# A change to a kernel

A Trainium2 kernel in Tile. Each change is traced through the code before it is run; then its result is given, and at the end why.

## The inputs

From the reference program:

~~~python
D_MODEL = 2048
BATCH = 1
SEQ = 256
DEPTH = 1
MIX_WIDTH = D_MODEL
POOL_WIDTH = MIX_WIDTH // 2
RWKV_WIDTH = MIX_WIDTH - POOL_WIDTH
POOL_WINDOWS = (2, 4, 8, 16)
N_POOL_GROUPS = len(POOL_WINDOWS)
POOL_GROUP = POOL_WIDTH // N_POOL_GROUPS
HEAD_SIZE = 64
N_RWKV_HEADS = RWKV_WIDTH // HEAD_SIZE
D_DECAY_LORA = 64
D_AAA_LORA = 64
D_MV_LORA = 32
D_GATE_LORA = 160
D_FF = 4 * D_MODEL
D_PLE = 256
NORM_EPS = 1e-6
GN_EPS = 64e-5
SHIFT_WIDTH = 3 * RWKV_WIDTH + D_DECAY_LORA + D_AAA_LORA + D_GATE_LORA
IN_WIDTH = POOL_WIDTH + SHIFT_WIDTH
kernel_name = "hymba_pool_rwkv7_hybrid"
_drawn_inputs = setup_inputs
def setup_inputs(seed: int = 0) -> dict:
    key = jax.random.key(seed)
    ks = iter(jax.random.split(key, 40))
    f32 = jnp.float32
    def nrm(shape, scale):
        return jax.random.normal(next(ks), shape, f32) * scale
    def unif(shape, lo, hi):
        return jax.random.uniform(next(ks), shape, f32, minval=lo, maxval=hi)
    L, Lm1, D, R = DEPTH, DEPTH - 1, D_MODEL, RWKV_WIDTH
    return {
        "x": nrm((BATCH, SEQ, D), 1.0),
        "p": nrm((DEPTH, BATCH, SEQ, D_PLE), 1.0),
        "attn_norm": 1.0 + nrm((L, D), 0.02),
        "w_in": nrm((L, D, IN_WIDTH), D ** -0.5),
        "mu_shift": unif((L, SHIFT_WIDTH), 0.0, 1.0),
        "w_vres_dn": nrm((Lm1, D, D_MV_LORA), D ** -0.5),
        "mu_vres": unif((Lm1, D_MV_LORA), 0.0, 1.0),
        "v0": nrm((Lm1, R), 0.5),
        "v_up": nrm((Lm1, D_MV_LORA, R), D_MV_LORA ** -0.5),
        "pool_w": nrm((L, N_POOL_GROUPS, POOL_GROUP, POOL_GROUP), POOL_GROUP ** -0.5),
        "pool_scale": 0.5 + nrm((L, POOL_WIDTH), 0.1),
        "w0": unif((L, R), -4.0, 1.0),
        "w_up": nrm((L, D_DECAY_LORA, R), D_DECAY_LORA ** -0.5),
        "a0": nrm((L, R), 0.3),
        "a_up": nrm((L, D_AAA_LORA, R), D_AAA_LORA ** -0.5),
        "g_up": nrm((L, D_GATE_LORA, R), D_GATE_LORA ** -0.5),
        "k_k": 0.85 + nrm((L, R), 0.05),
        "k_a": 1.0 + nrm((L, R), 0.05),
        "r_k": nrm((L, N_RWKV_HEADS, HEAD_SIZE), 0.1),
        "gn_g": 1.0 + nrm((L, R), 0.02),
        "gn_b": nrm((L, R), 0.02),
        "w_out": nrm((L, MIX_WIDTH, D), MIX_WIDTH ** -0.5),
        "mlp_norm": 1.0 + nrm((L, D), 0.02),
        "w_ffn_up": nrm((L, D, D_FF), D ** -0.5),
        "w_ffn_down": nrm((L, D_FF, D), D_FF ** -0.5),
        "ple_norm": 1.0 + nrm((L, D), 0.02),
        "w_ple_gate": nrm((L, D, D), D ** -0.5),
        "w_ple_proj": nrm((L, D_PLE, D), D_PLE ** -0.5),
        "final_norm": 1.0 + nrm((D,), 0.02),
    }
def setup_inputs(seed=0):
    import zlib
    import numpy as np
    out = dict(_drawn_inputs(seed))
    spreads = {}
    factors = {'attn_norm': 3.654,
     'k_k': 47.686,
     'k_a': 2.773,
     'gn_g': 155.484,
     'gn_b': 165.842,
     'mlp_norm': 10.407,
     'ple_norm': 200.0,
     'final_norm': 20.332,
     'p': 8.0,
     'pool_scale': 6.216,
     'w_ple_gate': 8.0,
     'w_ple_proj': 8.0}
    for name, (base, spread) in spreads.items():
        noise = np.random.default_rng([zlib.crc32(name.encode()), seed]).standard_normal(out[name].shape)
        drawn = base * np.exp(spread * noise) if base else spread * noise
        out[name] = __import__('jax').numpy.asarray(drawn.astype(out[name].dtype))
    for name, factor in factors.items():
        out[name] = (out[name] * factor).astype(out[name].dtype)
    return out
~~~

## The kernel

This version passes the check below. Parts that the changes do not touch are left out, as marked.

~~~python
import math
from contextlib import ExitStack
import concourse.bass as bass
import concourse.tile as tile
from concourse import mybir
from concourse._compat import with_exitstack
from concourse.masks import make_identity, make_upper_triangular
F32 = mybir.dt.float32
F32R = mybir.dt.float32r
AF = mybir.ActivationFunctionType
ALU = mybir.AluOpType
AX = mybir.AxisListType
PSUM = bass.MemoryType.PSUM
T = 256
D = 2048
NK = D // 128
# ... lines 17 to 53 left out
):
    nc = tc.nc
    const = ctx.enter_context(tc.tile_pool(name="const", bufs=1))
    wp = ctx.enter_context(tc.tile_pool(name="wp", bufs=3))
# ... lines 58 to 63 left out
    def rw_bank(name):
        return psr.tile([128, 512], F32, tag="rw", name=name)
# ... lines 66 to 71 left out
    def col(name, j):
        o = PARAM_COLS[name] + j
        return par_sb[:, o : o + 1]
# ... lines 75 to 80 left out
    ident = const.tile([128, 128], F32, name="ident")
    make_identity(nc, ident)
    ones = const.tile([128, 128], F32, name="ones")
    nc.vector.memset(ones, 1.0)
# ... lines 85 to 104 left out
    for g, win in enumerate(WINDOWS):
# ... lines 106 to 108 left out
    def make_bands():
        for g, win in enumerate(WINDOWS):
# ... lines 111 to 114 left out
            nc.vector.tensor_tensor(w1, w0[:, 0:128], ident, op=ALU.subtract)
            nc.vector.tensor_tensor(w0[:, 0:16], w0[:, 0:16], edge[:, g], op=ALU.mult)
            nc.vector.tensor_tensor(w0[:, 0:128], w0[:, 0:128], ident, op=ALU.subtract)
    m0, m1 = PARAM_COLS["mu_r"], PARAM_COLS["mu_wag"] + 3
    omu = const.tile([128, m1 - m0], F32, name="omu")
    oka = const.tile([128, 8], F32, name="oka")
    def derived():
        ka0 = PARAM_COLS["k_a"]
        nc.vector.tensor_scalar(omu, par_sb[:, m0:m1], -1.0, 1.0, op0=ALU.mult, op1=ALU.add)
        nc.vector.tensor_scalar(oka, par_sb[:, ka0 : ka0 + 8], -1.0, 1.0, op0=ALU.mult, op1=ALU.add)
        nc.vector.scalar_tensor_tensor(cen, jsum, -1.0 / 64.0, ident, op0=ALU.mult, op1=ALU.add)
    def load_raw(src, n, name):
        raw = wp.tile([128, 1024], F32, tag="raw", name=f"raw_{name}")
        nc.sync.dma_start(raw[:, 0:n], src)
        return raw
    def split_w(raw, name):
        wh = wp.tile([128, 1024], F32R, tag="wh", name=f"wh_{name}")
        wl = wp.tile([128, 1024], F32R, tag="wl", name=f"wl_{name}")
        with tc.high_priority(20000):
            for a in range(2):
                nc.scalar.activation(wh[:, a * 512 : (a + 1) * 512], raw[:, a * 512 : (a + 1) * 512], AF.Copy)
            nc.vector.tensor_tensor(wl, raw, wh.bitcast(F32), op=ALU.subtract)
        return [(t_h, t_l) for t_h, t_l in zip((wh[:, 0:512], wh[:, 512:1024]), (wl[:, 0:512], wl[:, 512:1024]))]
    def split_sb(h_ap, l_ap, src_ap):
        nc.scalar.activation(h_ap, src_ap, AF.Copy)
        nc.vector.tensor_tensor(l_ap, src_ap, h_ap.bitcast(F32), op=ALU.subtract)
    def prod_cols(banks, tiles, wh, wl, ah, al, first, last, ct0=0):
        for ct, c0 in enumerate(tiles, ct0):
            o = banks[ct // 2][:, (ct % 2) * T : (ct % 2 + 1) * T]
            w_h, w_l = wh[:, c0 : c0 + 128], wl[:, c0 : c0 + 128]
            nc.tensor.matmul(o, w_h, ah, start=first and ct % 2 == 0, stop=False, skip_group_check=True)
            nc.tensor.matmul(o, w_h, al, start=False, stop=False, skip_group_check=True)
            nc.tensor.matmul(o, w_l, ah, start=False, stop=last, skip_group_check=True)
    def prod_toks(banks, wh, wl, ah, al, first, last, tts=(0, 1), n=512):
        for tt in tts:
            a_h, a_l = ah[:, tt * 128 : (tt + 1) * 128], al[:, tt * 128 : (tt + 1) * 128]
            o = banks[tt][:, 0:n]
            nc.tensor.matmul(o, a_h, wh[:, 0:n], start=first, stop=False)
            nc.tensor.matmul(o, a_h, wl[:, 0:n], start=False, stop=False)
            nc.tensor.matmul(o, a_l, wh[:, 0:n], start=False, stop=last)
    def gemm_cols(src, acts, name, consume, hooks=()):
        banks = [mm_bank(f"{name}_b{i}") for i in range(2)]
        nkp = src.shape[0]
        hooks = dict(hooks)
        for kp in range(nkp):
# ... lines 160 to 171 stand in the diff
        kps = list(range(src.shape[0])) if kps is None else kps
        hooks = dict(hooks)
        for i, kp in enumerate(kps):
# ... lines 175 to 187 stand in the diff
    def pace(us):
        if beside:
            beside[2] += us
            while beside and beside[2] >= beside[1]:
                beside[2] -= beside[1]
                if next(beside[0], beside) is beside:
                    beside.clear()
    def advance():
        try:
            us = next(queue[0])
            pace(us)
            return us
        except StopIteration:
            queue.pop(0)
            return 0.0
    def fill(us):
        while us > 0 and queue:
            us -= advance()
    def finish(gen):
        while any(g is gen for g in queue):
            advance()
    def queued(gen):
        queue.append(gen)
        return gen
    def run(gen):
        for _ in gen:
            pass
    def a8(slot, name, dt=F32):
        return act.tile([128, 2048], dt, tag=f"a{slot}", name=name)
    def rms_stat(srcs, name):
        s4 = const.tile([128, 2, 2], F32, tag="s4", bufs=2, name=f"s4_{name}")
        for tt in range(2):
            for hf in range(2):
                junk = fp.tile([128, 1024], F32, tag="junk", bufs=1, name=f"junk_{name}{tt}{hf}")
                nc.scalar.activation(
                    junk, srcs[tt][:, hf * 1024 : (hf + 1) * 1024], AF.Square, accum_out=s4[:, tt, hf : hf + 1]
                )
        ss = const.tile([128, 2], F32, tag="ss", bufs=2, name=f"ss_{name}")
        nc.vector.tensor_tensor(ss, s4[:, :, 0], s4[:, :, 1], op=ALU.add)
        return ss
    def rms_inv(ss, name):
        rs = const.tile([128, 2], F32, tag="rs", bufs=2, name=f"rs_{name}")
        nc.scalar.activation(rs, ss, AF.Sqrt, bias=eps_n, scale=1.0 / D)
        nc.vector.reciprocal(rs, rs)
        return rs
    hT_h = [a8(2 + i, f"hTh{i}", F32R) for i in range(2)]
    hT_l = [a8(4 + i, f"hTl{i}", F32R) for i in range(2)]
    def hT(k):
        o = (k % 8) * T
        return hT_h[k // 8][:, o : o + T], hT_l[k // 8][:, o : o + T]
    rp = rctx.enter_context(tc.tile_pool(name="rp", bufs=1))
    def e4(tag):
        return rp.tile([128, 4, T], F32, tag=tag, name=f"{tag}_t")
    hsel_f = rp.tile([8, 512], F32, tag="BKt", name="hsel_f")
# ... lines 242 to 246 left out
    def flat(t_):
        return t_.rearrange("p a t -> p (a t)")
    def shift_evac(dst, src, mu_ap, omu_ap):
        nc.scalar.activation(dst, src, AF.Copy, scale=omu_ap)
        nc.vector.scalar_tensor_tensor(
            dst[:, 1:T], src[:, 0 : T - 1], mu_ap, dst[:, 1:T], op0=ALU.mult, op1=ALU.add
        )
    wag_banks = [mm_bank(f"wag_b{i}") for i in range(2)]
    xq = [rp.tile([128, 2, 4, T], F32, tag="AR", bufs=2, name=f"xq{i}") for i in range(2)]
    sbank = rw_bank("sbank")
    def xt(k):
        return xq[k // 8][:, k // 4 % 2, k % 4]
    def load_xT(k0, n):
        nc.sync.dma_start(xq[k0 // 8][:, k0 // 4 % 2, k0 % 4 : k0 % 4 + n], xT[:, k0 : k0 + n, :])
    def squares(q):
        sq = rp.tile([128, 4, T], F32, tag=f"q{q}", name=f"sqx{q}")
        nc.scalar.activation(sq, xq[q // 2][:, q % 2], AF.Square)
        nc.vector.tensor_tensor(sq[:, 0:2], sq[:, 0:2], sq[:, 2:4], op=ALU.add)
        nc.vector.tensor_tensor(sq[:, 0], sq[:, 0], sq[:, 1], op=ALU.add)
        return sq
    wag_rows = {}
    def load_wag(tag, k0, n):
        wr = rp.tile([128, n, 288], F32, tag=tag, name=f"wag{k0}")
        nc.sync.dma_start(wr, w_wag[:, k0 : k0 + n, :])
        wag_rows.update({k0 + i: wr[:, i] for i in range(n)})
    halves_tags = [("tA", "tB"), ("tC", "tD")]
    def wag_prod(k0, n):
        th, tl = halves_tags[0]
        halves_tags.reverse()
        wh, wl = (rp.tile([128, n, 288], F32R, tag=tg, name=f"wag{hl}{k0}") for tg, hl in ((th, "h"), (tl, "l")))
        for i in range(n):
            k = k0 + i
            nc.scalar.activation(hT(k)[0], xt(k), AF.Copy, scale=col("attn_norm", k))
            nc.scalar.activation(wh[:, i], wag_rows[k], AF.Copy)
        for i in range(n):
            k = k0 + i
            h, l = hT(k)
            nc.vector.tensor_tensor(wl[:, i], wag_rows[k], wh[:, i].bitcast(F32), op=ALU.subtract)
            nc.vector.scalar_tensor_tensor(l, xt(k), col("attn_norm", k), h.bitcast(F32), op0=ALU.mult, op1=ALU.subtract)
        for i in range(n):
            k = k0 + i
            prod_toks(wag_banks, wh[:, i], wl[:, i], *hT(k), k == 0, k == NK - 1, n=288)
    sums = []
    def head():
        load_xT(0, 1)
# ... lines 292 to 303 stand in the diff
        load_xT(8, 4)
        fill(2.7)
        sums.append(squares(0))
        wag_prod(6, 2)
        load_wag("BKt", 10, 3)
        load_xT(12, 4)
        wag_prod(8, 2)
        fill(2.7)
# ... lines 312 to 325 stand in the diff
                nc.tensor.matmul(
                    sbank[:, tt : tt + 1], sums[q][:, 0, tt * 128 : (tt + 1) * 128], ones[:, 0:1],
                    start=i == 0 and tt == 0, stop=i == 1, skip_group_check=True,
                )
    rs1 = const.tile([128, 2], F32, tag="rs", bufs=2, name="rs_n1")
    s_bc = rp.tile([128, T], F32, tag="sbc", name="s_bc")
    def head_norm():
        dgs = rp.tile([128, 2, 128], F32, tag="gu", name="dgs")
        nc.scalar.activation(rs1, sbank[:, 0:2], AF.Sqrt, bias=eps_n, scale=1.0 / D)
        nc.vector.reciprocal(rs1, rs1)
        for tt in range(2):
            nc.vector.tensor_scalar_mul(dgs[:, tt], ident, rs1[:, tt : tt + 1])
        fill(1.4)
        s_ps = rw_bank("s_ps")[:, 0:T]
        for tt in range(2):
            nc.tensor.matmul(s_ps[:, tt * 128 : (tt + 1) * 128], ones, dgs[:, tt], start=True, stop=True)
        nc.scalar.activation(s_bc, s_ps, AF.Copy)
    zf = const.tile([128, 3, T], F32, name="zf")
    zwa, zg, zg2 = zf[:, 0], zf[:, 1], zf[0:64, 2]
    def wag_out():
        wagS = rp.tile([128, 576], F32, tag="SC", bufs=2, name="wagS")
        for tt in range(2):
            nc.scalar.activation(wagS[:, tt * 288 : (tt + 1) * 288], wag_banks[tt][:, 0:288], AF.Copy, scale=rs1[:, tt : tt + 1])
        tb, tb2 = rw_bank("wagT"), rw_bank("wagT2")
        for tt in range(2):
            c0 = tt * 288
            for i in range(2):
                nc.tensor.transpose(tb[:, i * T + tt * 128 : i * T + (tt + 1) * 128], wagS[:, c0 + i * 128 : c0 + (i + 1) * 128], ident)
            nc.tensor.transpose(tb2[0:32, tt * 128 : (tt + 1) * 128], wagS[:, c0 + 256 : c0 + 288], ident)
        mw = PARAM_COLS["mu_wag"]
        for i, (nm, src, pn) in enumerate((("zwa", tb[:, 0:T], 128), ("zg", tb[:, T : 2 * T], 128), ("zg2", tb2[0:32, 0:T], 32))):
            dst = zf[0:pn, i, :]
            shift_evac(dst, src, col("mu_wag", i)[0:pn], omu[0:pn, mw - m0 + i : mw - m0 + i + 1])
            if i == 0:
                nc.scalar.activation(dst[0:64], dst[0:64], AF.Tanh)
            else:
                nc.scalar.activation(dst, dst, AF.Sigmoid)
        nc.scalar.activation(zf[32:64, 2, :], zf[0:32, 2, :], AF.Copy)
    def z_product(i, tag, mu_name, gi, hooks=()):
        box = []
        def consume(banks):
            dst = e4(tag)
            for bank in banks:
                b3 = bank.rearrange("p (a t) -> p a t", a=2)
                with tc.high_priority(30000):
                    nc.vector.tensor_tensor(b3, b3, s_bc.unsqueeze(1).to_broadcast([128, 2, T]), op=ALU.mult)
            for p in range(4):
                c = PARAM_COLS[mu_name] - m0 + 4 * gi + p
                with tc.high_priority(30000):
                    shift_evac(dst[:, p, :], banks[p // 2][:, p % 2 * T : (p % 2 + 1) * T], col(mu_name, 4 * gi + p), omu[:, c : c + 1])
            box.append(dst)
        return box, queued(gemm_cols(w_in[i + gi], hT, f"{tag}{gi}", consume, hooks))
    def pair_tile(tag, name, **kw):
        t_ = rp.tile([128, 2, 512], F32R, tag=tag, name=name, **kw)
        return t_[:, 0, :], t_[:, 1, :]
    def block_sum(src, name, consume):
        s = flat(src)
        for hf in range(2):
            b = rw_bank("bsum")
            nc.tensor.matmul(b, jsum, s[:, hf * 512 : (hf + 1) * 512], start=True, stop=True)
            consume(hf, b)
    def prod3(o, lh, ll, rh, rl, first=True, last=True):
        nc.tensor.matmul(o, lh, rh, start=first, stop=False, skip_group_check=True)
        nc.tensor.matmul(o, lh, rl, start=False, stop=False, skip_group_check=True)
        nc.tensor.matmul(o, ll, rh, start=False, stop=last, skip_group_check=True)
    ybuf = a8(1, "ybuf")
    def yb(gi, i):
        if gi == 0:
            return ybuf[:, i * 1024 : (i + 1) * 1024].rearrange("p (a t) -> p a t", a=4)
        return e4(("tF", "tC")[i])
    def rwkv_lora(gi):
        raw = rp.tile([128, 512], F32, tag="tF", name=f"wa{gi}")
        nc.sync.dma_start(raw, wa_up[:, gi * 512 : (gi + 1) * 512])
        st = {}
        sg, aa = e4("tA"), e4("tD")
        for half in range(2):
            if half:
                fill(0.7)
            bw, ba = rw_bank("lw"), rw_bank("la")
            for bk, r in ((bw, slice(0, 64)), (ba, slice(64, 128))):
                for j in range(2):
                    pc_ = slice((half * 2 + j) * 128, (half * 2 + j + 1) * 128)
                    nc.tensor.matmul(bk[:, j * T : (j + 1) * T], raw[r, pc_], zwa[r], start=j == 0, stop=True, skip_group_check=True)
            for j in range(2):
                p = half * 2 + j
                nc.scalar.activation(sg[:, p, :], bw[:, j * T : (j + 1) * T], AF.Sigmoid, bias=col("w0", 4 * gi + p))
                nc.scalar.activation(aa[:, p, :], ba[:, j * T : (j + 1) * T], AF.Sigmoid, bias=col("a0", 4 * gi + p))
        cs = e4("tB")
        for p in range(4):
            nc.vector.tensor_tensor_scan(cs[:, p, :], rmask, sg[:, p, :], 0.0, op0=ALU.mult, op1=ALU.add)
        P, EI = e4("tA"), e4("tC")
        nc.scalar.activation(P, cs, AF.Exp, scale=-WDEC)
        nc.scalar.activation(EI, cs, AF.Exp, scale=WDEC)
        pc = rp.tile([128, 4, 4], F32, tag="pc", bufs=2, name=f"pc{gi}")
# ... lines 420 to 422 left out
    def rwkv_k(gi, st, zk):
        P, EI, aa = st["P"], st["EI"], st["aa"]
        sq, kkn, k2 = e4("tF"), e4("tB"), e4("tE")
        with tc.high_priority(30000):
            for p in range(4):
                nc.scalar.activation(sq[:, p, :], zk[:, p, :], AF.Square, scale=col("k_k", 4 * gi + p))
        nc.scalar.activation(warm, sq[:, 3, 0:1], AF.Sqrt)
        fill(5.4)
        nb = rw_bank("kkn")
        for hf in range(2):
            h = flat(sq)[:, hf * 512 : (hf + 1) * 512]
            for j in range(2):
                for tt in range(2):
                    o = tt * 8 + (2 * hf + j) * 2
                    ts_ = slice(j * T + tt * 128, j * T + (tt + 1) * 128)
                    first = hf == 0 and j == 0 and tt == 0
                    nc.tensor.matmul(nb[:, o : o + 2], h[:, ts_], jhead, start=first, stop=True, skip_group_check=True)
        rn = rp.tile([128, 16], F32, tag="rn", name=f"rn{gi}")
        with tc.high_priority(30000):
# ... lines 442 to 444 left out
        fill(3.2)
        nb = rw_bank("rnT")
        for tt in range(2):
            nc.tensor.transpose(nb[0:8, tt * 128 : (tt + 1) * 128], rn[:, tt * 8 : tt * 8 + 8], ident)
        rnh, rnl = (t_[0:8, 0:T] for t_ in pair_tile("tE", f"rnp{gi}"))
        with tc.high_priority(30000):
            split_sb(rnh, rnl, nb[0:8, 0:T])
        fill(1.8)
        for half in range(2):
            b = rw_bank("rnb")
            for j in range(2):
                p = half * 2 + j
                o = b[:, j * T : (j + 1) * T]
                nc.tensor.matmul(o, hsel[:, p * 128 : (p + 1) * 128], rnh, start=j == 0, stop=False, skip_group_check=True)
                nc.tensor.matmul(o, hsel[:, p * 128 : (p + 1) * 128], rnl, start=False, stop=True, skip_group_check=True)
            for j in range(2):
                p = half * 2 + j
                with tc.high_priority(30000):
                    nc.vector.scalar_tensor_tensor(
                        kkn[:, p, :], zk[:, p, :], col("k_k", 4 * gi + p), b[:, j * T : (j + 1) * T], op0=ALU.mult, op1=ALU.mult
# ... lines 465 to 469 left out
        nc.vector.tensor_tensor(k2, k2, zk, op=ALU.mult)
        AR = rp.tile([128, 4, 4, 2, 64], F32, tag="AR", bufs=2, name=f"AR{gi}")
# ... lines 472 to 485 left out
    def rwkv_r(gi, st, zr):
        P, AR, k2 = st["P"], st["AR"], st["k2"]
        nc.vector.tensor_tensor(
            AR.rearrange("p a c i t -> p (a c) i t")[:, :, 1, :],
            zr.rearrange("p a (c t) -> p (a c) t", t=64),
            P.rearrange("p a (c t) -> p (a c) t", t=64),
            op=ALU.mult,
        )
        rk = yb(gi, 0)
        for p in range(4):
            nc.vector.scalar_tensor_tensor(
                rk[:, p, :], zr[:, p, :], col("r_k", 4 * gi + p), k2[:, p, :], op0=ALU.mult, op1=ALU.mult
            )
        st["rk"] = rk
    def rwkv_scores(gi, st, cs=(0, 1, 2, 3)):
        AR, BK = st["AR"], st["BK"]
# ... lines 502 to 537 left out
    def inverse(gi, st):
# ... lines 539 to 541 left out
        AT, X, tmp = (
            rp.tile([96, 32, 32], F32, tag=tg, name=f"{nm}{gi}") for nm, tg in zip(("AT", "X", "tmp"), tags)
# ... lines 544 to 555 left out
        for k in range(31):
            n, m = k + 1, 31 - k
            t_ = tmp.rearrange("u j t -> u (j t)")[:, 0 : n * m].rearrange("u (j t) -> u j t", t=m)
# ... lines 559 to 599 left out
    def rwkv_values(gi, st, zv):
        uvs = [rp.tile([128, 2, 8, 64], F32, tag=f"q{i}", name=f"UV{gi}_{i}") for i in range(2)]
        UV = [uvs[c // 2][:, c % 2] for c in range(4)]
        for tt in range(2):
            b = rw_bank("vt")
            for p in range(4):
                nc.tensor.matmul(b[:, p * 128 : (p + 1) * 128], zv[:, p, tt * 128 : (tt + 1) * 128], cen, start=True, stop=True)
            for i in range(2):
                with tc.high_priority(30000):
                    nc.scalar.activation(flat3(UV[2 * tt + i])[64:128], b[i * 64 : (i + 1) * 64, :], AF.Copy)
        bon = st["rk"]
        bf, vf = flat(bon), flat(zv)
        block_sum(
            st["rk"], f"rk{gi}",
            lambda hf, b: nc.vector.tensor_tensor(
                bf[:, hf * 512 : (hf + 1) * 512], b, vf[:, hf * 512 : (hf + 1) * 512], op=ALU.mult
            ),
        )
        st["UV"] = UV
    def rwkv_core(gi, st):
# ... lines 620 to 644 left out
        for c in range(4):
# ... lines 646 to 675 left out
            if c < 3:
# ... lines 677 to 682 left out
                add = sb[:, 0:256].rearrange("j (p i) -> j p i", i=64)
# ... lines 684 to 711 left out
    def group_norm(gi, tt, ysb):
        with tc.high_priority(25000):
# ... lines 714 to 716 left out
            nc.vector.tensor_reduce(vs, sq, axis=AX.X, op=ALU.add)
            nc.scalar.activation(vs, vs, AF.Sqrt, bias=eps_g, scale=1.0 / 64.0)
            nc.vector.reciprocal(vs, vs)
            nc.vector.tensor_tensor(ysb, ysb, vs.unsqueeze(2).to_broadcast([128, 8, 64]), op=ALU.mult)
        return ysb
    def group_out(gi, tt, ysb, YT):
        b = rw_bank("yt")
        for p in range(4):
            nc.tensor.transpose(b[:, p * 128 : (p + 1) * 128], flat3(ysb)[:, p * 128 : (p + 1) * 128], ident)
        for p in range(4):
            nc.scalar.activation(
                YT[:, p, tt * 128 : (tt + 1) * 128], b[:, p * 128 : (p + 1) * 128], AF.Identity,
                scale=col("gn_g", 4 * gi + p), bias=col("gn_b", 4 * gi + p),
            )
    def rwkv_out(gi, YT, bon, mg):
        raw = rp.tile([128, 768], F32, tag="gu", name=f"gu{gi}")
        nc.sync.dma_start(raw[:, 0:512], g_up[0:128, gi * 512 : (gi + 1) * 512])
        for half in range(2):
            c0 = gi * 512 + half * 256
            nc.sync.dma_start(raw[half * 32 : half * 32 + 32, 512:768], g_up[128:160, c0 : c0 + 256])
        yf = flat(YT)
        banks = [rw_bank("gt") for half in range(2)]
        for p in range(4):
            o = banks[p // 2][:, p % 2 * T : (p % 2 + 1) * T]
            nc.tensor.matmul(o, raw[:, p * 128 : (p + 1) * 128], zg, start=p % 2 == 0, stop=False, skip_group_check=True)
        for j in range(2):
            for half in range(2):
                r = slice(half * 32, half * 32 + 32)
                nc.tensor.matmul(
                    banks[half][:, j * T : (j + 1) * T], raw[r, 512 + j * 128 : 640 + j * 128], zg2[r],
                    start=False, stop=True, skip_group_check=True,
                )
        for half in range(2):
            hs = slice(half * 512, (half + 1) * 512)
            nc.vector.tensor_tensor(yf[:, hs], yf[:, hs], flat(bon)[:, hs], op=ALU.add)
            nc.vector.tensor_tensor(yf[:, hs], yf[:, hs], banks[half], op=ALU.mult)
            split_sb(mg[:, hs], mg[:, 1024 + half * 512 : 1536 + half * 512], yf[:, hs])
    def pool_in(i, banks):
        zt = rp.tile([128, 2, 512], F32, tag="zr" if i else "zk", name=f"zt{i}")
        with tc.high_priority(30000):
            for tt in range(2):
                nc.scalar.activation(zt[:, tt], banks[tt], AF.Copy, scale=rs1[:, tt : tt + 1])
        return zt
    def pool_chunk(i, zt):
        ds_ = []
        for wi in range(2):
            fill(1.6)
            g = 2 * i + wi
            bank = mm_bank(f"pd{g}")
            for ct in range(2):
                c = slice(wi * 256 + ct * 128, wi * 256 + ct * 128 + 128)
                nc.tensor.matmul(
                    bank[:, ct * T : ct * T + 144], zt[:, 0, c], wband[:, g, 0:144],
                    start=ct == 0, stop=False, skip_group_check=True,
                )
                nc.tensor.matmul(
                    bank[:, ct * T + 128 : ct * T + T], zt[:, 1, c], wband[:, g, 144:272],
                    start=False, stop=True, skip_group_check=True,
                )
            dh, dl = pair_tile((("tA", "tC"), ("tA", "tD"))[i][wi], f"d{g}")
            split_sb(dh, dl, bank)
            ds_.append([t_.rearrange("p (a t) -> p a t", a=2) for t_ in (dh, dl)])
        return ds_
    def pool_weights(i):
        praw = load_raw(pool_w[i].rearrange("p w k n -> p (w k n)"), 1024, f"pw{i}")
        t_ = rp.tile([128, 2, 2, 512], F32R, tag="AR", bufs=2, name=f"pws{i}")
        for wi in range(2):
            split_sb(t_[:, wi, 0], t_[:, wi, 1], praw[:, wi * 512 : (wi + 1) * 512])
        return [(t_[:, wi, 0], t_[:, wi, 1]) for wi in range(2)]
    def pool_mix(i, ds_, pws):
        mp = a8(1 + i, f"mp{i}", F32R)
        with tc.high_priority(30000):
            for wi in range(2):
                wh, wl = pws[wi]
                g = 2 * i + wi
                dh, dl = ds_[wi]
                bank = mm_bank(f"pm{g}")
                for k in range(2):
                    prod_cols([bank], (k * 256, k * 256 + 128), wh, wl, dh[:, k, :], dl[:, k, :], k == 0, k == 1)
                for ct in range(2):
                    j = 2 * wi + ct
                    src = bank[:, ct * T : (ct + 1) * T]
                    h_ap = mp[:, j * T : (j + 1) * T]
                    nc.scalar.activation(h_ap, src, AF.Copy, scale=col("pool_scale", 2 * g + ct))
                    nc.vector.scalar_tensor_tensor(
                        mp[:, 1024 + j * T : 1024 + (j + 1) * T], src, col("pool_scale", 2 * g + ct), h_ap.bitcast(F32),
                        op0=ALU.mult, op1=ALU.subtract,
                    )
        return mp
    zk0, p_zk0 = z_product(4, "zk", "mu_k", 0)
    zr0, p_zr0 = z_product(2, "zr", "mu_r", 0)
    zv0, p_zv0 = z_product(6, "zv", "mu_v", 0)
    zk1, p_zk1 = z_product(4, "zk", "mu_k", 1)
    zr1, p_zr1 = z_product(2, "zr", "mu_r", 1)
    pool = []
    p_zp0 = queued(gemm_toks(w_in[0], hT, "zp0", lambda banks: pool.append(pool_in(0, banks))))
    zv1, p_zv1 = z_product(6, "zv", "mu_v", 1)
    p_zp1 = queued(gemm_toks(w_in[1], hT, "zp1", lambda banks: pool.append(pool_in(1, banks))))
    head()
    head_norm()
    wag_out()
    early.close()
    fill(4.0)
    st0 = rwkv_lora(0)
    finish(p_zk0)
    rwkv_k(0, st0, zk0[0])
    finish(p_zr0)
    rwkv_r(0, st0, zr0[0])
    fill(7.0)
    rwkv_scores(0, st0)
    beside += [inverse(0, st0), 1.65, 0.0]
    rwkv_sources(0, st0)
    finish(p_zv0)
    st1 = rwkv_lora(1)
    finish(p_zk1)
    rwkv_k(1, st1, zk1[0])
    finish(p_zr1)
    rwkv_r(1, st1, zr1[0])
    run(beside.pop(0) if beside else ())
    beside.clear()
    rwkv_values(0, st0, zv0[0])
    make_bands()
    fill(7.0)
    rwkv_scores(1, st1)
    fill(1.4)
    rwkv_merge(0, st0)
    beside += [inverse(1, st1), 0.95, 0.0]
    fill(2.4)
    core0 = rwkv_core(0, st0)
    mg0 = a8(0, "mg0", F32R)
    rwkv_out(0, *rwkv_norm1(0, *core0), mg0)
    rwkv_sources(1, st1)
    finish(p_zp0)
    ds0 = pool_chunk(0, pool[0])
    pws0 = pool_weights(0)
    finish(p_zv1)
    fill(4.0)
    mixes = [pool_mix(0, ds0, pws0), None]
    run(beside.pop(0) if beside else ())
    beside.clear()
    rwkv_merge(1, st1)
    rwkv_values(1, st1, zv1[0])
    xr = [a8(3 + tt, f"x{tt}") for tt in range(2)]
    for tt in range(2):
        nc.sync.dma_start(xr[tt], x[tt * 128 : (tt + 1) * 128, :])
    def mix(k):
        m, j = mixes[k // 4], k % 4
        return m[:, j * T : (j + 1) * T], m[:, 1024 + j * T : 1024 + (j + 1) * T]
    def residual(banks, n):
        for tt in range(2):
            xs = xr[tt][:, n * 512 : (n + 1) * 512]
            with tc.high_priority(30000):
                nc.vector.tensor_tensor(xs, banks[tt], xs, op=ALU.add)
    mixes += [mg0]
    o_a = [
        queued(gemm_toks(w_out[n], mix, f"o{n}a", lambda banks, n=n: residual(banks, n), (4, 5, 0, 1))) for n in range(4)
    ]
    fill(1.5)
    core1 = rwkv_core(1, st1)
    finish(p_zp1)
    pws1 = pool_weights(1)
    core1 = rwkv_norm1(1, *core1)
    ds1 = pool_chunk(1, pool[1])
    mg1 = a8(5, "mg1", F32R)
    rwkv_out(1, *core1, mg1)
    fill(4.0)
    mixes[1] = pool_mix(1, ds1, pws1)
    mixes += [mg1]
    for g_ in o_a:
        finish(g_)
    order.close()
    rctx.close()
    fp = ctx.enter_context(tc.tile_pool(name="fp", bufs=1))
# ... lines 890 to 892 left out
    def gemm_wide(src, acts, name, consume):
        for half in range(2):
            bank = wide_bank(f"{name}_w{half}")
            for kq in range(4):
                raw = load_raw(src[half, kq].rearrange("p a n -> p (a n)"), 1024, f"{name}{half}_{kq}")
                for a, (wh, wl) in enumerate(split_w(raw, f"{name}{half}_{kq}")):
                    for b in range(2):
                        k = kq * 4 + 2 * a + b
                        hl = acts(k)
                        cs = [slice(b * 256 + ct * 128, b * 256 + ct * 128 + 128) for ct in range(2)]
                        for ct in range(2):
                            nc.tensor.matmul(
                                bank[:, ct, :].rearrange("p (s t) -> p s t", s=2), wh[:, cs[ct]], hl,
                                start=k == 0, stop=False, skip_group_check=True,
                            )
                        for ct in range(2):
                            nc.tensor.matmul(
                                bank[:, ct, 0:T], wl[:, cs[ct]], hl[:, 0, :], start=False, stop=k == 15, skip_group_check=True
                            )
            consume(half, bank)
    def transposed(name):
        hl = fp.tile([128, 2, NK, T], F32R, tag="h2", name=name)
        h, l = hl[:, 0], hl[:, 1]
        def part(norm, n):
            for j2 in range(2 * n, 2 * n + 2):
                if j2 % 2 == 0:
                    b = wide_bank(f"{name}t")
                for jj in range(2):
                    j = 2 * j2 + jj
                    for tt in range(2):
                        nc.tensor.transpose(
                            b[:, j2 % 2, jj * T + tt * 128 : jj * T + (tt + 1) * 128], xr[tt][:, j * 128 : (j + 1) * 128], ident
                        )
                for jj in range(2):
                    j = 2 * j2 + jj
                    src = b[:, j2 % 2, jj * T : (jj + 1) * T]
                    nc.scalar.activation(h[:, j, :], src, AF.Copy, scale=col(norm, j))
                    nc.vector.scalar_tensor_tensor(
                        l[:, j, :], src, col(norm, j), h[:, j, :].bitcast(F32), op0=ALU.mult, op1=ALU.subtract
                    )
        return part, lambda k: hl[:, :, k, :]
    h2_part, h2 = transposed("h2")
    for n in range(4):
        run(gemm_toks(w_out[n], mix, f"o{n}", lambda banks: residual(banks, n), (6, 7, 2, 3)))
        h2_part("mlp_norm", n)
    s2 = const.tile([128, 2], F32, name="s2sq")
    def inv_ms():
        ss2 = rms_stat(xr, "n2")
        nc.vector.tensor_scalar(s2, ss2, 1.0 / D, NORM_EPS, op0=ALU.mult, op1=ALU.add)
# ... lines 942 to 944 left out
    def keep():
        kp = len(kept)
        raw = fp.tile([128, 1024], F32, tag="graw", bufs=2, name=f"graw{kp}")
        nc.sync.dma_start(raw, w_gate[3, kp].rearrange("p a n -> p (a n)"))
        w = fp.tile([128, 2048], F32R, tag="y", bufs=8, name=f"gk{kp}")
        wh, wl = w[:, 0:1024], w[:, 1024:2048]
        for a in range(2):
            nc.scalar.activation(wh[:, a * 512 : (a + 1) * 512], raw[:, a * 512 : (a + 1) * 512], AF.Copy)
        nc.vector.tensor_tensor(wl, raw, wh.bitcast(F32), op=ALU.subtract)
# ... lines 954 to 956 left out
    def activation_sums(box, kp, r):
# ... lines 958 to 961 left out
        t_ = fp.tile([128, 1024], F32, tag="junk", bufs=1, name=f"s{kp}")
# ... lines 963 to 969 left out
    def down_sweep(hf, pair, ys, sboxes, hooks=(), between=None, seven=SEVEN):
        nm = f"d{hf}{pair}"
        hooks = dict(hooks)
        b2, b4, b3, bx = (mm_bank(f"{nm}_b{i}") for i in range(4))
# ... lines 974 to 976 left out
        banks = {"2": b2, "3": b3, "4": b4, "x": bx, "1": b1, "5": b5, "6": b6, "7": b7}
        for kp in range(16):
# ... lines 979 to 985 left out
        def prod(n, a_, w_):
            first, last = left[n] == todo[n], left[n] == 1
# ... lines 988 to 992 left out
        def halves_of(src, name, own=False):
            pool, kw = (fp, dict(bufs=2)) if own else (wp, {})
            wh = pool.tile([128, 1024], F32R, tag="graw" if own else "wh", name=f"wh_{name}", **kw)
            wl = pool.tile([128, 1024], F32R, tag="graw" if own else "wl", name=f"wl_{name}", **kw)
# ... lines 997 to 1004 left out
        def add(tt, c, src):
            nc.vector.scalar_tensor_tensor(xs(tt, c), src, s2[:, tt : tt + 1], xs(tt, c), op0=ALU.mult, op1=ALU.add)
        for q, kp in enumerate((0, 2, 1, 4, 3, *range(5, 16)) if pair else range(16)):
# ... lines 1008 to 1012 left out
            if kp in seven:
# ... lines 1014 to 1016 left out
                t_ = a8(1, f"t{nm}_{kp}")
# ... lines 1018 to 1052 left out
        for n, tt, c in (("2", 0, 0), ("4", 1, 0), ("3", 0, 1), ("x", 1, 1)):
# ... lines 1054 to 1100 left out
    def gated(tt, n0, n, slot, src, last=False):
# ... lines 1102 to 1104 left out
        nc.scalar.activation(gt, src, AF.Sigmoid, scale=rs3[:, tt : tt + 1])
# ... lines 1106 to 1116 left out
    def kept_product(tt, c0, n, name):
        bank = mm_bank(name)
        o, ts_ = bank[:, 0:n], slice(tt * 128, (tt + 1) * 128)
        for k in range(NK):
            hl = h3(k)
            a_h, a_l = hl[:, 0, ts_], hl[:, 1, ts_]
            wh, wl = (w[:, c0 : c0 + n] for w in kept[k // 2][k % 2])
# ... lines 1124 to 1148 left out
def _layout(i):
# ... lines 1150 to 1155 left out
    def halves(w):
# ... lines 1157 to 1163 left out
    w_in = a["w_in"][0]
# ... lines 1165 to 1193 left out
def kernel(**inputs):
# ... lines 1195 to 1201 left out
    for name, v in _layout(inputs).items():
        v = _np.ascontiguousarray(v)
        arrays[f"in_{name}_dram"] = v
        args.append(nc.dram_tensor(f"in_{name}_dram", v.shape, _mybir.dt.from_np(v.dtype), kind="ExternalInput").ap())
    args.append(nc.dram_tensor("out_0_dram", (T, D), _mybir.dt.float32, kind="ExternalOutput").ap())
# ... lines 1207 to 1210 left out
~~~

## The check

Each version is built for the chip and then run in the instruction-level simulator with its race detector on. The run must end, and the outputs must be finite and agree with the reference within bounds. A version can fail by a data race, a semaphore race, a deadlock, NaN or inf, wrong values, a read of memory that it has not written, or a refusal by the build. The simulator fills memory that was never written with NaN and refuses most reads of bytes that still belong to an earlier tile. Tile gives a tile its slot at its first write; tiles of one tag take their slots in the order in which the code first writes them, while other ready work may be reordered; a deadlock over slots is found when the kernel is built.

## Change 1, to the kernel above

~~~diff
--- before.py
+++ after.py
@@ -160,12 +160,21 @@
             if kp in hooks:
                 hooks[kp]()
             raw = load_raw(src[kp].rearrange("p a n -> p (a n)"), 1024, f"{name}_{kp}")
-            for a, (wh, wl) in enumerate(split_w(raw, f"{name}_{kp}")):
-                k = kp * 2 + a
-                ah, al = acts(k)
-                for ct in range(4):
-                    prod_cols(banks[ct // 2 : ct // 2 + 1], (ct * 128,), wh, wl, ah, al, k == 0, k == 2 * nkp - 1, ct % 2)
-                    yield 0.36
+            halves = split_w(raw, f"{name}_{kp}")
+            for part in range(2):
+                for a in range(2):
+                    k = kp * 2 + a
+                    ah, al = acts(k)
+                    for ct in range(4):
+                        o = banks[ct // 2][:, (ct % 2) * T : (ct % 2 + 1) * T]
+                        w_ = halves[a][part][:, ct * 128 : (ct + 1) * 128]
+                        if part:
+                            nc.tensor.matmul(o, w_, ah, start=False, stop=k == 2 * nkp - 1, skip_group_check=True)
+                            yield 0.12
+                        else:
+                            nc.tensor.matmul(o, w_, ah, start=k == 0 and ct % 2 == 0, stop=False, skip_group_check=True)
+                            nc.tensor.matmul(o, w_, al, start=False, stop=False, skip_group_check=True)
+                            yield 0.24
         consume(banks)
     def gemm_toks(src, acts, name, consume, kps=None, hooks=()):
         banks = [mm_bank(f"{name}_b{i}") for i in range(2)]
@@ -175,13 +184,22 @@
             if kp in hooks:
                 hooks[kp]()
             raw = load_raw(src[kp].rearrange("p a n -> p (a n)"), 1024, f"{name}_{kp}")
-            for a, (wh, wl) in enumerate(split_w(raw, f"{name}_{kp}")):
-                k = kp * 2 + a
-                a_ = acts(k)
-                ah, al = a_ if isinstance(a_, tuple) else (a_[:, 0, :], a_[:, 1, :])
-                for tt in range(2):
-                    prod_toks(banks, wh, wl, ah, al, i + a == 0, i == len(kps) - 1 and a == 1, (tt,))
-                    yield 0.68
+            halves = split_w(raw, f"{name}_{kp}")
+            for part in range(2):
+                for a in range(2):
+                    k = kp * 2 + a
+                    a_ = acts(k)
+                    ah, al = a_ if isinstance(a_, tuple) else (a_[:, 0, :], a_[:, 1, :])
+                    for tt in range(2):
+                        ts_ = slice(tt * 128, (tt + 1) * 128)
+                        if part:
+                            last = i == len(kps) - 1 and a == 1
+                            nc.tensor.matmul(banks[tt], ah[:, ts_], halves[a][1], start=False, stop=last)
+                            yield 0.23
+                        else:
+                            nc.tensor.matmul(banks[tt], ah[:, ts_], halves[a][0], start=i + a == 0, stop=False)
+                            nc.tensor.matmul(banks[tt], al[:, ts_], halves[a][0], start=False, stop=False)
+                            yield 0.45
         consume(banks)
     queue = []
     beside = []
@@ -292,12 +310,14 @@
         load_wag("tE", 0, 1)
         load_xT(1, 1)
         load_wag("tF", 1, 1)
+        wag_prod(0, 1)
+        wag_prod(1, 1)
+        fill(0.3)
         load_xT(2, 2)
         load_wag("zr", 2, 2)
+        fill(2.4)
         load_xT(4, 4)
         load_wag("zv", 4, 3)
-        wag_prod(0, 1)
-        wag_prod(1, 1)
         wag_prod(2, 2)
         wag_prod(4, 2)
         load_wag("BK", 7, 3)
@@ -312,14 +332,14 @@
         sums.append(squares(1))
         load_wag("tE", 13, 3)
         wag_prod(10, 2)
-        wag_prod(12, 2)
         nc.vector.tensor_tensor(sums[1][:, 0], sums[1][:, 0], sums[0][:, 0], op=ALU.add)
         fill(2.7)
+        wag_prod(12, 2)
         sums.append(squares(2))
         wag_prod(14, 2)
         sums.append(squares(3))
         nc.vector.tensor_tensor(sums[3][:, 0], sums[3][:, 0], sums[2][:, 0], op=ALU.add)
-        fill(4.1)
+        fill(2.7)
         derived()
         for tt in range(2):
             for i, q in enumerate((1, 3)):
~~~

### Trace

1. The hunks in order.
   - `gemm_cols`: one load and split per `kp`. All eight `wh` steps (two matmuls, `yield 0.24`) now come first, then eight `wl` steps (one matmul, `yield 0.12`). Touches the two mm banks, tags `raw`/`wh`/`wl`, and `acts(k)`.
   - `gemm_toks`: the same reorder, with yields 0.45 and 0.23, over full 512-column banks.
   - `head`, first part: `wag_prod(0, 1)` and `wag_prod(1, 1)` move up. `fill(0.3)` comes before `load_xT(2, 2)`, and `fill(2.4)` comes after `load_wag("zr", 2, 2)` but before `wag_prod(2, 2)`.
   - `head`, second part: `wag_prod(12, 2)` moves behind `fill(2.7)`, and the last fill goes from 4.1 to 2.7.

2. `gemm_cols` flags. At `kp=0`, part 0, a=0, ct=0 has `start=k == 0 and ct % 2 == 0`, true on bank 0. ct=1 has start false on bank 0, ct=2 is true on bank 1, and ct=3 is false. Each bank gets one start, and it is the first matmul there. The Trainium skill's PSUM page says first_mm clears the bits of the whole 2 KiB bank, so the ct=1 columns are found clear and overwritten, and the ct=0 columns are not cleared again. Later steps accumulate. At `kp=7`, k=15 and part 1, stop is true. Per k the products are wh·ah, wh·al and wl·ah, the same three terms as `prod_cols`. This closes.

3. `gemm_toks` flags. `banks[tt]` is 512 fp32, one bank. Start is true at i=0, a=0, part 0, the first matmul of each bank. The terms are ah·wh, al·wh and ah·wl. The old set was a_h·wh, a_h·wl and a_l·wh, so the sum is the same. `ah[:, ts_]` holds for both the tuple and the 3-D form. Stop falls at a=1, part 1. This closes.

4. Weight slots: does holding `halves` for both a need more slots? `split_w` already wrote one 1024-wide `wh` and one `wl` for both a, and `wp` has bufs=3. No new tile and no new tag appears. This closes.

5. What does a fill in `head` run? Before `head()` the queue holds `p_zk0` first, a `gemm_cols(w_in[4], hT, ...)`. `beside` is still empty, so `pace` does nothing. `hooks` is empty. `fill` loops `while us > 0 and queue: us -= advance()`. Nothing in `fill` knows which hT blocks exist, so only the amounts in `head` keep the GEMM behind `wag_prod`.

6. Who writes hT? `wag_prod(k0, n)` writes `hT(k)[0]` with `nc.scalar.activation(hT(k)[0], xt(k), ...)` and the low part with `scalar_tensor_tensor(l, ...)`. After `wag_prod(0, 1)` and `wag_prod(1, 1)`, only k=0 and k=1 are written: columns 0..511 of `hT_h[0]` and `hT_l[0]`. `kp=0` of the GEMM reads exactly k=0,1. `kp=1` reads k=2,3, columns 512..1023, which `wag_prod(2, 2)` writes after `fill(2.4)`.

7. `fill(0.3)`: 0.3 − 0.24 = 0.06, still positive, then −0.18. Two steps run, (a=0, ct=0) and (a=0, ct=1), reading hT(0) only. Both are written. This closes.

8. `fill(2.4)`: what remains in `kp=0` is six steps of 0.24 and eight of 0.12, 1.44 + 0.96 = 2.40. The budget equals the remainder on paper. Does the loop condition `us > 0` come out false after the fourteenth step? That depends on double rounding, so it is worked out.

9. Unit u = 2^-55, the spacing of doubles in [0.125, 0.25). The double of 0.24 is N = 0x1EB851EB851EB8 units. The double of 0.12 is exactly N/2. The double of 2.4 is 0x13333333333333 times 16u, and this equals 10N exactly. Without rounding the result would be exactly zero.
   - First subtraction: 10N − N = 9N, about 2.16, in [2, 4) where the grid is 16u. N ends in hex 8, so 9N is 8 modulo 16, a tie. In 16u units it is 0x13333333333333 − 0x1EB851EB851EB.8, whose low digits are 0x333 − 0x1EB.8 = 0x147.8. Ties go to even, so the low digits become 0x148. The result is 9N + 8.
   - Second: 8N + 8, about 1.92, grid 8u, N a multiple of 8: exact.
   - Third to fifth: 7N + 8, 6N + 8 and 5N + 8, in [1, 2): exact.
   - Sixth: 4N + 8, about 0.96, finer grid: exact.
   - Eight subtractions of N/2 remove 4N in all. N/2 is a whole number of u (N is even) and every intermediate value is below 1, with a grid of 4u or finer. N/2 ends in hex C, a multiple of 4, so each is exact.
   - Left over: 8u = 2^-52, which is greater than zero.

10. The loop therefore calls `advance()` a fifteenth time. The generator resumes past the last `yield 0.12` of `kp=0` and enters `kp=1`. It emits `load_raw` and `split_w`, then k = 2, `ah, al = acts(2)`, and at ct=0 the matmuls `nc.tensor.matmul(o, w_, ah, ...)` and `(o, w_, al, ...)`. Their moving operands are `hT_h[0][:, 512:768]` and `hT_l[0][:, 512:768]`.

11. Could a write still precede that read? `wag_prod(2, 2)` comes later in program order, so its write of block 2 is a write after this read, and dependencies keep it behind. The tile comes from `a8(2, ...)`/`a8(4, ...)` and the printed lines write its blocks in `wag_prod` only. Block 2 is unwritten when read on every schedule. The simulator holds NaN there.

12. Remaining places. The later fills start with one `kp=1` step taken. `fill(2.7)` after `wag_prod(6, 2)` runs through `kp=1` (2.64 left) into `kp=2`, k=4, which is written. The next ends in `kp=3`, k=6..7, also written. The fill before `wag_prod(12, 2)` needs at most `kp=4`, k=8..9, written by `wag_prod(8, 2)`. Moving `wag_prod(12, 2)` keeps k ascending on the wag banks, so start at k=0 and stop at k=15 stay right. The `tE` and `tF` loads for rows 0 and 1 are consumed before reuse. These close.

13. Weighing: the GEMM reorders hold. The new `fill(2.4)` equals the rest of `kp=0` only in exact arithmetic, and the first subtraction rounds up by 2^-52. One step of `kp=1` is emitted before `wag_prod(2, 2)`, so hT(2) is read before it was ever written. The forecast is a failure by a read of unwritten memory.

Verdict before the run: it reads memory that it has not written, or goes out of bounds (chance of passing: 6 in 100).

### Result

The version read memory that it had not written, or went out of bounds.

~~~text
RuntimeError: Attempt to read data for sbuf tensor hTh0_152 (id: 23) accessed memory that's uninitialized
~~~

## Trying a fix

Steps 8 to 11 found this fault. `hTh0` is `hT_h[0]`, read at block 2 by the fifteenth step of `fill(2.4)`, before `wag_prod(2, 2)`. The budget must end inside the fourteenth step: 2.34 lies midway between 2.28 and 2.40.

~~~diff
--- before.py
+++ after.py
@@ -316,5 +316,5 @@
         load_xT(2, 2)
         load_wag("zr", 2, 2)
-        fill(2.4)
+        fill(2.34)
         load_xT(4, 4)
         load_wag("zv", 4, 3)
~~~

Thirteen steps leave about 0.06 and the fourteenth takes it to about -0.06, so `kp=1` is not entered. The four later fills in `head` then end in `kp=1`, `kp=2`, `kp=3` and `kp=4`, whose blocks are written by then. The step counts shift, and no tile or tag is added. An order fault hidden by the early stop remains the main risk, a small one. Chance of passing: 89 in 100.

The patched version passed the check.

The run confirms the cure; the patched version was not run on a chip. The fourteenth step of that fill ends the budget about 0.06 below zero, so `kp=1` stays behind `wag_prod(2, 2)`. In that fill only that one early step is given up. "The budget must end inside the fourteenth step" is too strong: a fill behind `wag_prod(2, 2)` would also do. `fill` itself still checks no block, so retimed yields can reopen the gap.

## Why change 1 failed

The rule comes from the code: `fill` stops on an amount, not on which hT blocks exist. Before the change the first `fill` in `head()` stood after `wag_prod(4, 2)`, so every block that its steps could reach was written.

A chip would be harmed (not run): the code issues the read before the only write, so zk0 takes whatever SBUF held.

The trace in hindsight. The forecast was right. Steps 8 to 10 decided it, and a recount gives the same. The result settles that the extra step is really emitted, and the tensor named fits step 10. The pass of the patched version, in which only that budget differs, bears this out. One false place: step 12 says "`fill(2.7)` after `wag_prod(6, 2)`", but that fill stands after `wag_prod(4, 2)` and `load_xT(8, 4)`, and before `wag_prod(6, 2)`. In the failing version it reaches k=4, which `wag_prod(4, 2)` has already written, so that place still closes.

To carry over. Where a change places a time-budgeted `fill` just before the producer of the next block, count the generator's steps and evaluate the stop condition in floating point; a budget equal to the remaining sum can run one step too many.
